# A change to a kernel

A Trainium2 kernel in Tile. Each change is traced through the code before it is run; then its result is given, and at the end why.

## The inputs

From the reference program:

~~~python
D_MODEL = 1024
BATCH = 1
SEQ = 256
DEPTH = 2
CTX_LEN = 256
GRID_W = 64
Q_BLOCK = 128
ROPE_THETA = 10000.0
NORM_EPS = 1e-6
HY_WIDTH = D_MODEL // 4
HY_SHORT = 3
HY_EMB = 33
HY_FILTER_HIDDEN = 64
HY_FAST_DECAY = 0.3
HY_SLOW_DECAY = 1.5
HY_DECAY_TARGET = 1e-2
DIFF_HEADS = 4
DIFF_WIDTH = D_MODEL // 4
DIFF_V_DIM = DIFF_WIDTH // DIFF_HEADS
DIFF_QK_DIM = DIFF_V_DIM // 2
GQA_HEAD_DIM = 64
GQA_WIDTH = D_MODEL // 2
GQA_HEADS = GQA_WIDTH // GQA_HEAD_DIM
GQA_KV_HEADS = GQA_HEADS // 4
GQA_REP = GQA_HEADS // GQA_KV_HEADS
MIX_WIDTH = HY_WIDTH + DIFF_WIDTH + GQA_WIDTH
OFF_DQ = 3 * HY_WIDTH
OFF_DK = OFF_DQ + 2 * DIFF_HEADS * DIFF_QK_DIM
OFF_DV = OFF_DK + 2 * DIFF_HEADS * DIFF_QK_DIM
OFF_GQ = OFF_DV + DIFF_WIDTH
OFF_GK = OFF_GQ + GQA_WIDTH
OFF_GV = OFF_GK + GQA_KV_HEADS * GQA_HEAD_DIM
IN_COLS = OFF_GV + GQA_KV_HEADS * GQA_HEAD_DIM
IN_SPLITS = [OFF_DQ, OFF_DK, OFF_DV, OFF_GQ, OFF_GK, OFF_GV]
D_FF = 256 * math.ceil(8 * D_MODEL / 3 / 256)
~~~

The reference program's inputs, by name, type and shape:

~~~text
x: float32 [1, 256, 1024]
c: float32 [1, 1024]
ctx: float32 [1, 256, 1024]
c_ctx: float32 [1024]
w_ada: float32 [2, 1024, 6144]
b_ada: float32 [2, 6144]
g_mix: float32 [2, 1024]
g_ffn: float32 [2, 1024]
w_in: float32 [2, 1024, 2304]
w_out: float32 [2, 1024, 1024]
hy_conv_w: float32 [2, 3, 768]
hy_conv_b: float32 [2, 768]
hy_w1: float32 [2, 33, 64]
hy_b1: float32 [2, 64]
hy_w2: float32 [2, 64, 64]
hy_b2: float32 [2, 64]
hy_w3: float32 [2, 64, 512]
hy_freq: float32 [2, 64]
hy_skip: float32 [2, 256]
diff_lq1: float32 [2, 32]
diff_lk1: float32 [2, 32]
diff_lq2: float32 [2, 32]
diff_lk2: float32 [2, 32]
diff_subln: float32 [2, 64]
gqa_qnorm: float32 [2, 64]
gqa_knorm: float32 [2, 64]
ffn_wg: float32 [1, 1024, 2816]
ffn_wu: float32 [1, 1024, 2816]
ffn_wd: float32 [1, 2816, 1024]
moe_router: float32 [1, 1024, 8]
moe_wg: float32 [1, 8, 1024, 3584]
moe_wu: float32 [1, 8, 1024, 3584]
moe_wd: float32 [1, 8, 3584, 1024]
g_final: float32 [1024]
~~~

## The kernel

This version passes the check below. Parts that the changes do not touch are left out, as marked.

~~~python
import math
from contextlib import ExitStack
import numpy as np
import concourse.bass as bass
import concourse.tile as tile
from concourse import mybir
from concourse._compat import with_exitstack
F32 = mybir.dt.float32
F32R = mybir.dt.float32r
I32 = mybir.dt.int32
AF = mybir.ActivationFunctionType
OP = mybir.AluOpType
AX = mybir.AxisListType
PSUM = bass.MemoryType.PSUM
D = 1024
KC = D // 128
SEQ = 256
DEPTH = 2
HY = 256
DFF = 2816
NE = 8
DFFE = 3584
EPS = 1e-6
DH, DQK, DV = 4, 32, 64
GH, GKV, GD = 8, 2, 64
OFF_DQ, OFF_DK, OFF_DV, OFF_GQ, OFF_GK = 768, 1024, 1280, 1536, 2048
R_CW, R_CB, R_SKIP, R_SUB, R_B1, R_B2, R_FREQ, R_GM, R_GF, R_BA = 0, 18, 24, 26, 27, 28, 29, 30, 38, 46
R_ALL = 94
MAGIC = 12582912.0
TWO_PI_HI = 6.28125
# ... lines 31 to 43 stand in the diff
    V, S, G, PE = nc.vector, nc.scalar, nc.gpsimd, nc.tensor
    def show(name, ap):
        if dbg is not None and name in dbg:
            nc.sync.dma_start(dbg[name], ap)
    def show4(name, aps):
        if dbg is not None and name in dbg:
            for t, ap in enumerate(aps):
                nc.sync.dma_start(dbg[name][:, t], ap)
    dr = ctx.enter_context(tc.tile_pool(name="spill", bufs=1, space=bass.MemoryType.DRAM))
    kq = ctx.enter_context(tc.tile_pool(name="keep", bufs=1))
    pa = ExitStack()
    kp = pa.enter_context(tc.tile_pool(name="consts", bufs=1))
    psum = pa.enter_context(tc.tile_pool(name="psum", bufs=2, space=PSUM))
    def bank(group, dt=F32):
        return psum.tile([128, 512], dt, name="ps" + group, tag=group, bufs=4 if group == "a" else 2)
    def run(g):
        for _ in g:
            pass
    def merge(*streams):
        done = [0] * len(streams)
        while True:
            left = [(done[j] / n, j) for j, (_, n) in enumerate(streams) if done[j] < n]
            if not left:
                break
            j = min(left)[1]
            next(streams[j][0], None)
            done[j] += 1
        for g, _ in streams:
# ... lines 72 to 75 left out
    def fr(ap):
        return ap.bitcast(F32)
# ... lines 78 to 84 left out
    identr = kq.tile([128, 128], F32R, name="identr")
    V.tensor_copy(identr, kc1[:, 0:128])
    nhalf = kq.tile([128, 16], F32, name="nhalf")
    V.memset(nhalf, -0.5)
    cst = kp.tile([128, KC, 32], F32, name="cst")
    V.memset(cst, 0.0)
    rT, gn, lam = [], [], []
    for i in range(DEPTH):
        rT.append(kp.tile([128, 128], F32, name=f"rT{i}"))
        ps = bank("t")
        PE.transpose(ps[:, 0:128], rows[:, i], ident)
# ... lines 96 to 100 left out
    def head_params():
        nc.sync.dma_start(vecs, I["p_vecs"].rearrange("(o l) c -> o l c", o=1).to_broadcast([128, 2, 256]))
        nc.sync.dma_start(rope, I["k_rope"].rearrange("(t p) c -> p t c", p=128))
        for i in range(DEPTH):
            V.tensor_scalar(vecs[:, i, 0:64], vecs[:, i, 0:64], -GD ** -0.5, None, op0=OP.mult)
            gn.append(vecs[:, i, 0:128].rearrange("p (a d) -> p a d", a=2))
            lam.append(kp.tile([128, 1], F32, name=f"lam{i}"))
# ... lines 108 to 116 left out
    def filters():
        with tc.tile_pool(name="flt", bufs=1) as fp:
# ... lines 119 to 132 left out
            for j in range(4):
# ... lines 134 to 136 left out
                S.activation(t[:, 0], raw, AF.Copy)
                G.tensor_sub(t[:, 1], raw, fr(t[:, 0]))
                dft.append(t)
                yield
            a = feat
            for w, r in ((w1.rearrange("k l n -> k (l n)"), R_B1), (w2, R_B2)):
                ps = bank("s")
                PE.matmul(ps[:, 0:256], w, a, start=True, stop=True)
                y = fp.tile([128, 256], F32, name="y", tag="hh")
                k = fp.tile([128, 256], F32, name="k", tag="hl")
# ... lines 147 to 149 left out
                G.tensor_scalar(k, k, MAGIC, None, op0=OP.subtract)
# ... lines 151 to 156 left out
            for i in range(DEPTH):
                o = slice(64 * i, 64 * i + 64)
                hd = []
                for t in range(2):
                    ps = bank("s")
                    PE.matmul(ps, a[o, 128 * t:128 * t + 128], w3[o], start=True, stop=True)
                    hd.append(fp.tile([128, 512], F32, name="hd", tag="hd", bufs=2))
                    V.tensor_mul(hd[t], ps, dec[:, t])
                    yield
                Hf[i] = dr.tile([128, 2, 2, 256], F32, name=f"hf{i}")
                for j in range(2):
# ... lines 168 to 173 left out
                    hh = fp.tile([128, 2, 256], F32R, name="hh", tag="hh")
                    hl = fp.tile([128, 2, 256], F32R, name="hl", tag="hl")
# ... lines 176 to 189 left out
    wp = pa.enter_context(tc.tile_pool(name="w", bufs=2))
    wk = pa.enter_context(tc.tile_pool(name="wk", bufs=2))
    up = pa.enter_context(tc.tile_pool(name="up", bufs=1))
    def wraw(src, a, b, pool=None, bufs=3):
        raw = (pool or wp).tile([128, a, b], F32, name="raw", tag="raw", bufs=bufs)
        nc.sync.dma_start(raw, src)
        return raw
    def wload(src, a, b, raw=None):
        raw = wraw(src, a, b) if raw is None else raw
        hi = wp.tile([128, a, b], F32R, name="whi", tag="whi")
        lo = wp.tile([128, a, b], F32R, name="wlo", tag="wlo")
# ... lines 201 to 203 left out
    def rows_k(w, c0, n, k0=0, k1=KC):
        return w[128 * k0:128 * k1, c0:c0 + n].rearrange("(k p) n -> p k n", p=128)
    def mm3(ps, l, r, first, last):
        PE.matmul(ps, l[0], r[0], start=first, stop=False)
        PE.matmul(ps, l[0], r[1], start=False, stop=False)
        PE.matmul(ps, l[1], r[0], start=False, stop=last)
    held, ada_tag = {}, ["t"]
# ... lines 211 to 225 left out
    def ada_cols(i, v, r=None, *pool, hbs=(0, 1)):
        yield from ada_part(i, v, *pool, hbs=hbs)
        adp = held.pop((i, v)) if 1 in hbs else held[i, v]
        ps = bank("t")
        k0, k1 = 4 * hbs[0], 4 * hbs[-1] + 4
# ... lines 231 to 252 left out
    def ada_sum(i, v, n, then, *args):
        acc = [wk.tile([128, D], F32, name="acc", tag="aTl" if s else "aTh") for s in range(n)]
        for k in range(KC):
            for hb in range(2):
                sl = slice(512 * hb, 512 * hb + 512)
                raw = wk.tile([128, 512], F32, name="raw", tag="t2k", bufs=4)
                c0 = D * v + 512 * hb
# ... lines 260 to 269 left out
    def sum_cols(i, v, acc, ones, r=None):
        n = len(acc)
        ps = bank("t")
# ... lines 273 to 293 left out
    def load_x(s):
        xs = [wk.tile([128, D], F32, name="xn", tag="aTl" if s else "aTh") for _ in range(2)]
# ... lines 296 to 298 left out
    def normed(H, s, xs=None):
        ss = wk.tile([128, 2, 2], F32, name="ss", tag="ss", bufs=2)
        rs = wk.tile([128, 2], F32, name="rs", tag="rs", bufs=2)
        if xs is None:
            srcs = H[2 * s:2 * s + 2]
            xs = [wk.tile([128, D], F32, name="xn", tag="aTl" if s else "aTh") for _ in range(2)]
        else:
            srcs = xs
        for hb in range(2):
            for t in range(2):
                sq = wk.tile([128, 512], F32, name="sq", tag="e", bufs=5)
# ... lines 310 to 317 left out
        ps = bank("ts"[k2 % 2])
# ... lines 319 to 333 left out
        for s, xs in enumerate(xss):
            for k2 in range(KC // 2):
                modulate(s, turn_x(xs, k2), k2, col_a, col_b, uh, ul)
    def xblock(u, w, c0, n, tiles, take, pst=None, done=0):
# ... lines 338 to 340 left out
        for k0 in range(done, KC, kc):
            hi, lo = wload(rows_k(w, c0, n, k0, k0 + kc), kc, n)
# ... lines 343 to 365 left out
    def evac(dst, src):
        evac_n[0] += 1
        if evac_n[0] % 2:
            S.activation(dst, src, AF.Copy)
        else:
            V.tensor_copy(dst, src)
# ... lines 372 to 383 left out
        ps = bank("t")
        for c in range(nk):
            PE.transpose(ps[:, 128 * c:128 * c + 128], a[:, 128 * c:128 * c + 128], ident)
        at = half_of("aTh")
# ... lines 388 to 403 left out
    def mixer(i, u, streams, pools, begun, first, extra):
# ... lines 405 to 408 left out
        def take_dqk(t, ps):
# ... lines 410 to 424 left out
            for g in range(0 if isq else 2, 4):
# ... lines 426 to 428 left out
                dst = (qT if g < 2 else kT)[:, 4 * (g % 2):4 * (g % 2) + 4, 128 * t:128 * t + 128]
# ... lines 430 to 497 left out
        def head_norm(src, nh, t, j):
            sq = wk.tile([128, nh, GD], F32, name="hsq", tag="t2k", bufs=4)
            ss = wk.tile([128, nh], F32, name="hss", tag=f"hss{j}", bufs=2)
# ... lines 501 to 512 left out
        def take_gq(g):
            def take(t, ps):
                r = head_norm(ps[:, 0:256].rearrange("p (h d) -> p h d", d=GD), 4, t, 0)
                st = wk.tile([128, 4, 2, GD], F32R, name="gst", tag="e", bufs=5)
                S.activation(st[:, :, 0], r, AF.Copy)
                V.tensor_sub(st[:, :, 1], r, fr(st[:, :, 0]))
                sf = st.rearrange("p h a d -> p h (a d)")
                ps = bank("t", F32R)
                for m in range(4):
                    PE.transpose(ps[:, 128 * m:128 * m + 128], sf[:, m], identr)
                evac(qg[0][:, 4 * g:4 * g + 4, 128 * t:128 * t + 128], fr(ps).rearrange("p (m q) -> p m q", q=128))
# ... lines 524 to 552 left out
        def hy_blocks():
            for grp in (2, 1, 0):
                pst = [bank("a") for _ in range(2)]
                for k0 in (0, 4):
                    hi, lo = wload(rows_k(w, 256 * grp, 256, k0, k0 + 4), 4, 256)
# ... lines 558 to 577 left out
        qg.append(ap_.tile([128, GH, ntok], F32R, name="qg", tag="X1"))
# ... lines 579 to 649 left out
                    t = [wk.tile([128, streams, 256], F32, name="pt", tag="t2k", bufs=4) for _ in range(2)]
# ... lines 651 to 674 left out
        def diff_norm():
            on = wk.tile([128, 4, 256], F32, name="on", tag="st", bufs=1)
            for t in range(nq):
                p3 = od[:, t].rearrange("p (h d) -> p h d", d=64)
                sq = wk.tile([128, DH, 64], F32, name="dsq", tag="t2k", bufs=4)
                ss = wk.tile([128, DH], F32, name="dss", tag="dss", bufs=2)
# ... lines 681 to 702 left out
    def project(y, w, nq, gate, H):
        for hb in range(2):
            pst = [bank("a") for _ in range(nq)]
            order = (4, 6, 2, 0)
            for k0 in order:
                hi, lo = wload(rows_k(w, 512 * hb, 512, k0, k0 + 2), 2, 512)
# ... lines 709 to 722 left out
    def dense_ffn(u, gate, H, ap_):
        FT = DFF // 128
        half = FT // 2
        for fh in range(2):
            hh = ap_.tile([128, half, 512], F32R, name="hh", tag="hh")
            hl = ap_.tile([128, half, 512], F32R, name="hl", tag="hl")
            for f0 in range(0, half, 2):
                nf = min(2, half - f0)
                c0 = 128 * (fh * half + f0)
                kc = 1024 // (128 * nf)
                pst = [(bank("a"), bank("a")) for _ in range(nf)]
                for k0 in range(0, KC, kc):
                    ws = [wload(rows_k(I[n][0], c0, 128 * nf, k0, k0 + kc), kc, 128 * nf)
                          for n in ("ffn_wg", "ffn_wu")]
                    for j in range(nf):
                        cs = slice(128 * j, 128 * j + 128)
                        for ps, w in zip(pst[j], ws):
                            for k in range(kc):
                                mm3(ps, (w[0][:, k, cs], w[1][:, k, cs]), (u[0][:, k0 + k], u[1][:, k0 + k]),
                                    k0 + k == 0, k0 + k == KC - 1)
                        yield
                for j in range(nf):
                    pg, pu = pst[j]
                    sg = wk.tile([128, 512], F32, name="sg", tag="t2k", bufs=4)
                    S.activation(sg, pg, AF.Silu)
                    V.tensor_mul(sg, sg, pu)
                    S.activation(hh[:, f0 + j], sg, AF.Copy)
                    V.tensor_sub(hl[:, f0 + j], sg, fr(hh[:, f0 + j]))
            for hb in range(2):
                pst = [bank(g) for g in "stst"]
                for f0 in range(0, half, 2):
                    nf = min(2, half - f0)
                    r0 = 128 * (fh * half + f0)
                    hi, lo = wload(I["ffn_wd"][0][r0:r0 + 128 * nf, 512 * hb:512 * hb + 512]
                                   .rearrange("(k p) n -> p k n", p=128), nf, 512)
                    for t in range(4):
                        tk = slice(128 * t, 128 * t + 128)
                        for j in range(nf):
                            mm3(pst[t], (hh[:, f0 + j, tk], hl[:, f0 + j, tk]), (hi[:, j], lo[:, j]),
                                f0 + j == 0, f0 + j == half - 1)
                    yield
                for t in range(4):
                    residual(pst[t], t, hb, gate[t // 2], H)
    def new_u():
        uh = up.tile([128, KC, 512], F32R, name="uh", tag="uh")
        ul = up.tile([128, KC, 512], F32R, name="ul", tag="ul")
        return uh, ul
    def gates(i, v, n, pool):
        gts = [pool.tile([128, D], F32, name="gt", tag=f"gt{s}") for s in range(n)]
# ... lines 772 to 774 left out
    def begin():
        pst = {t: bank("a") for t in range(4)}
        def products(ts, ws):
            for t in ts:
                tk = slice(128 * t, 128 * t + 128)
                for k in range(4):
                    hi, lo = [x[:, k % 2] for x in ws[k // 2]]
                    mm3(pst[t], (u[0][:, k, tk], u[1][:, k, tk]), (hi, lo), k == 0, False)
        ET = mybir.EngineType
        with tc.tile_pool(name="start", bufs=1) as stp, tc.manual_schedule(
                engines={ET.PE, ET.Activation, ET.DVE, ET.SP}):
# ... lines 786 to 795 left out
            raws = [wraw(rows_k(I["w_in"][0], OFF_DQ, 512, k0, k0 + 2), 2, 512) for k0 in (0, 2)]
# ... lines 797 to 812 left out
    H = hp = None
    for i in range(DEPTH):
        last = i == DEPTH - 1
        n = 1 if last else 2
        u = new_u()
        if H is None:
            begun = begin()
        else:
            norm_T(cols[i, 1], cols[i, 0], *u, [normed(H, s) for s in range(2)])
        show(f"u{i}", fr(u[0]))
        with ExitStack() as mx:
            def pools(name):
                return mx.enter_context(tc.tile_pool(name=f"{name}{i}", bufs=1))
            y = mixer(i, u, n, pools, begun if i == 0 else None, ((filters(), 18),) if i == 0 else (),
                      () if last else ((ada_cols(i, 3), AP + 1),
                                       (chain(ada_cols(i, 4, R_GF), ada_part(i, 2)), 2 * AP + 1)))
        if H is None:
            hp = ctx.enter_context(tc.tile_pool(name="res", bufs=1, side="right"))
            H = []
            for j, nm in enumerate(("x", "ctx")):
                h = hp.tile([128, 2, D], F32, name="H", tag=f"H{j}")
                S.dma_start(h, I[nm].rearrange("o (t p) d -> p (o t) d", p=128))
                H += [h[:, 0], h[:, 1]]
        with tc.tile_pool(name=f"prj{i}", bufs=1) as gp:
            gt = [held.pop((i, 2))] if last else gates(i, 2, n, gp)
            run(project(y, I["w_out"][i], 2 * n, gt, H))
        show4(f"h{i}", H)
        if not last:
            u = new_u()
            norm_T(cols[i, 4], cols[i, 3], *u, [normed(H, s) for s in range(2)])
            with tc.tile_pool(name="ffn", bufs=1) as fp:
                gt = [fp.tile([128, D], F32, name="gt", tag=f"gt{s}") for s in range(n)]
                for v in (2, 5):
                    held[i + 1, v] = wk.tile([128, D], F32, name="adp", tag="adp", bufs=2)
                ones = fp.tile([128, 128], F32, name="ones")
                G.memset(ones, 1.0)
                merge((dense_ffn(u, gt, H, fp), 2 * (21 + 12)),
                      (chain(ada_sum(i, 5, 2, sum_rows, ones, gt),
                             ada_sum(i + 1, 0, 2, sum_cols, ones), ada_sum(i + 1, 1, 2, sum_cols, ones, R_GM),
                             ada_sum(i + 1, 3, 1, sum_cols, ones), ada_sum(i + 1, 4, 1, sum_cols, ones, R_GF),
                             ada_sum(i + 1, 2, 1, sum_rows, ones, [held[i + 1, 2]]),
                             ada_sum(i + 1, 5, 1, sum_rows, ones, [held[i + 1, 5]])), 7 * (2 * KC + 1)))
            show4("hffn", H)
    i = DEPTH - 1
# ... lines 857 to 862 stand in the diff
    gtf = mr.tile([128, D], F32, name="gtf")
    with tc.tile_pool(name="route", bufs=1) as rp:
        krow = rp.tile([128, 392], F32, name="krow")
        S.dma_start(krow, I["k_row"].to_broadcast([128, 392]))
        jlt = krow[:, 0:64].rearrange("p (e j) -> p e j", j=8)
        rr = krow[:, 64:128].rearrange("p (r e) -> p r e", e=8)
        ee = krow[:, 128:192].rearrange("p (r e) -> p r e", e=8)
        capr = krow[:, 192:200]
        slot = krow[:, 200:392]
        ones = rp.tile([128, 128], F32, name="ones")
# ... lines 873 to 875 left out
        rw = rp.tile([128, KC, NE], F32, name="rw")
        S.dma_start(rw, I["moe_router"][0].rearrange("(k p) e -> p k e", p=128))
        rws = rp.tile([128, KC, 2, NE], F32R, name="rws")
        V.tensor_copy(rws[:, :, 0], rw)
        V.tensor_sub(rws[:, :, 1], rw, fr(rws[:, :, 0]))
        ps = bank("t")
        for k in range(KC):
            for a in range(2):
                PE.matmul(ps[0:16, 0:256], rws[:, k].rearrange("p a e -> p (a e)"), u[a][:, k, 0:256],
                          start=(k == 0 and a == 0), stop=(k == KC - 1 and a == 1))
        lt = rp.tile([16, 256], F32, name="lt")
        V.tensor_copy(lt, ps[0:16, 0:256])
        ps = bank("t")
        for t in range(2):
            PE.transpose(ps[:, 16 * t:16 * t + 16], lt[:, 128 * t:128 * t + 128], ident[0:16, 0:16])
        lp = rp.tile([128, 2, 2, NE], F32, name="lp")
        V.tensor_copy(lp.rearrange("p t a e -> p (t a e)"), ps[:, 0:32])
        lg = rp.tile([128, 2, NE], F32, name="lg")
        V.tensor_add(lg, lp[:, :, 0], lp[:, :, 1])
        S.activation(gtf, held.pop((i, 5)), AF.Copy)
        utok = [mr.tile([128, 2, D], F32R, name="utok", tag="hA", bufs=2), hp.tile([128, 2, D], F32R, name="utok", tag="H1")]
        for a in range(2):
            for t in range(2):
                for kh in range(2):
                    ps = bank("s", F32R)
                    for k in range(4):
                        PE.transpose(ps[:, 128 * k:128 * k + 128], u[a][:, 4 * kh + k, 128 * t:128 * t + 128], identr)
                    S.activation(utok[a][:, t, 512 * kh:512 * kh + 512], fr(ps), AF.Copy)
        def place(val, n, name):
            sh = [128, n, NE, NE]
            a = val[:, :, None, :].to_broadcast(sh)
            b = val[:, :, :, None].to_broadcast(sh)
            gt1 = rp.tile(sh, F32, name=name + "_gt")
            eq1 = rp.tile(sh, F32, name=name + "_eq")
            pl = rp.tile([128, n, NE], F32, name=name + "_pl")
            V.tensor_tensor(gt1, a, b, op=OP.is_gt)
            V.tensor_tensor(eq1, a, b, op=OP.is_equal)
            V.tensor_mul(eq1, eq1, jlt[:, None].to_broadcast(sh))
# ... lines 914 to 916 left out
        mask = rp.tile([128, 2, NE], F32, name="mask")
        V.tensor_scalar(mask, place(lg, 2, "l"), 2.0, None, op0=OP.is_lt)
        lm = rp.tile([128, 2], F32, name="lm")
        V.reduce_max(lm, lg, axis=AX.X)
        ge = rp.tile([128, 2, NE], F32, name="ge")
        V.tensor_sub(ge, lg, lm[:, :, None].to_broadcast([128, 2, NE]))
# ... lines 923 to 925 left out
        V.reduce_sum(gs, ge, axis=AX.X)
        V.reciprocal(gs, gs)
        gates_e = mr.tile([128, 2, NE], F32, name="gates_e")
        V.tensor_mul(gates_e, ge, gs[:, :, None].to_broadcast([128, 2, NE]))
        pc = bank("t")
        PE.matmul(pc[:, 0:8], ones, mask[:, 0], start=True, stop=False)
        PE.matmul(pc[:, 0:8], ones, mask[:, 1], start=False, stop=True)
        PE.matmul(pc[:, 8:16], tri, mask[:, 0], start=True, stop=True)
        PE.matmul(pc[:, 16:24], ones, mask[:, 0], start=True, stop=False)
        PE.matmul(pc[:, 16:24], tri, mask[:, 1], start=False, stop=True)
        cnt = rp.tile([128, 1, NE], F32, name="cnt")
        V.tensor_copy(cnt[:, 0], pc[:, 0:8])
        pos = rp.tile([128, 2, NE], F32, name="pos")
        V.scalar_tensor_tensor(pos, mask, -1000.0, pc[:, 8:24].rearrange("p (t e) -> p t e", e=8), op0=OP.mult,
                               op1=OP.add)
        perm = rp.tile([128, NE, NE], F32, name="perm")
        V.tensor_tensor(perm, place(cnt, 1, "c")[:, 0, None, :].to_broadcast([128, NE, NE]), rr, op=OP.is_equal)
        def permuted(val, n, dst):
            sh = [128, n, NE, NE]
            tmp = rp.tile(sh, F32, name="ptmp", bufs=2)
            V.tensor_mul(tmp, val[:, :, None, :].to_broadcast(sh), perm[:, None].to_broadcast(sh))
            V.reduce_sum(dst, tmp, axis=AX.X)
        cs = rp.tile([128, 1, NE], F32, name="cs")
        permuted(cnt, 1, cs)
        ov = rp.tile([128, NE], F32, name="ov")
        V.tensor_tensor(ov, cs[:, 0], capr, op=OP.is_gt)
        ctl = rp.tile([128, 9], F32, name="ctl")
        V.reduce_sum(ctl[:, 8:9], ov, axis=AX.X)
        et = rp.tile([128, NE, NE], F32, name="et")
        V.tensor_mul(et, perm, ee)
        V.reduce_sum(ctl[:, 0:8], et, axis=AX.X)
        ctli = mr.tile([128, 9], I32, name="ctli")
        V.tensor_copy(ctli, ctl)
        posr = rp.tile([128, 2, NE], F32, name="posr")
# ... lines 960 to 966 stand in the diff
                V.tensor_scalar(pick[:, t, c0:c0 + w], slot[:, b:b + w], posr[:, t, r:r + 1], None, op0=OP.is_equal)
    show("um", fr(utok[0]))
    show("gates", gates_e)
    pa.close()
    ids = {}
    def ex(r):
        if r not in ids:
            v = nc.values_load(ctli[0:1, r:r + 1], engines=[mybir.EngineType.SP], min_val=0, max_val=NE - 1)
            ids[r] = bass.ds(v, 1)
        return ids[r]
    pm = ctx.enter_context(ExitStack())
    rawp = pm.enter_context(tc.tile_pool(name="raws", bufs=RAW))
# ... lines 979 to 993 stand in the diff
    def mload(src, a, b):
        return split_w(load_raw(src, a, b), a, b)
    def wblock(w, e, r0, nr, c0, ncol):
        src = w[0][e, r0:r0 + nr, c0:c0 + ncol]
        return src.rearrange("o (k p) n -> p (o k) n", p=128)
# ... lines 999 to 1007 stand in the diff
    def drive(rounds):
        flat = [(n, s) for n, rnd in enumerate(rounds) for s in rnd]
        raws, tiles, ahead = {}, {}, [0, 0]
        def load(upto):
            while ahead[0] < min(upto, len(flat)):
                raws[ahead[0]] = load_raw(flat[ahead[0]][1][1](), *flat[ahead[0]][1][2])
                ahead[0] += 1
        def split(rnd):
            while ahead[1] < len(flat) and flat[ahead[1]][0] <= rnd:
                s = flat[ahead[1]][1]
                load(ahead[1] + 1)
                raw = raws.pop(ahead[1])
                tiles[ahead[1]] = (raw,) + (split_w(raw, *s[2]) if s[3] else ())
                ahead[1] += 1
        load(RAW)
        first_tokens()
        split(0)
        n = 0
        with tc.manual_schedule(engines={mybir.EngineType.PE}):
            for r, rnd in enumerate(rounds):
                split(r + 1)
                for i, s in enumerate(rnd):
                    if s[3]:
                        s[3](tiles[n + i])
                for i, s in enumerate(rnd):
                    if s[4]:
                        s[4](tiles[n + i])
                    tiles.pop(n + i)
                n += len(rnd)
                load(n + RAW)
                for fn, args in due.pop(now[0], []):
                    fn(*args)
                now[0] += 1
                if r == len(rounds) - 3:
                    fin.append(Final())
            while due:
# ... lines 1044 to 1102 stand in the diff
                        cs = slice(512 * h, 512 * h + 512)
# ... lines 1104 to 1129 stand in the diff
            if j == 0:
# ... lines 1131 to 1161 stand in the diff
                    src = hB[r, fb][:, c:c + 2]
                    S.activation(s[:, 0], src, AF.Copy)
# ... lines 1164 to 1222 stand in the diff
        g = gates_r[:, t, r:r + 1]
        if not fin:
            V.scalar_tensor_tensor(sl, o, g, sl, op0=OP.mult, op1=OP.add)
        else:
            with tc.issue_after(newest[0].ins):
# ... lines 1228 to 1244 stand in the diff
                V.tensor_add(o, o, part)
            S.activation(self.sq, o, AF.Square, accum_out=self.ss[:, t, hb:hb + 1])
            (V if hb else G).tensor_mul(o, o, self.gf[:, 512 * hb:512 * hb + 512])
            if hb == 1:
                o, ss = self.o[t], self.ss[:, t]
                V.tensor_add(ss[:, 2:3], ss[:, 0:1], ss[:, 1:2])
                V.tensor_scalar(ss[:, 2:3], ss[:, 2:3], 1.0 / D, EPS, op0=OP.mult, op1=OP.add)
                G.tensor_tensor(ss[:, 2:3], ss[:, 2:3], nhalf[:, 0:1], op=OP.pow)
                if t == 0:
                    V.tensor_scalar(o, o, ss[:, 2:3], None, op0=OP.mult)
                else:
# ... lines 1256 to 1271 stand in the diff
                nc.sync.dma_start(raw, ud[a][:, 4 * kh:4 * kh + 4])
# ... lines 1273 to 1283 stand in the diff
                        wt = mload(wblock(w, es, 512 * kh, 512, 256 * fb, 256), 4, 256)
                        for j in range(2):
                            cs_ = slice(128 * j, 128 * j + 128)
                            for k in range(4):
                                kk = 4 * kh + k
                                mm3(ps[j], (wt[0][:, k, cs_], wt[1][:, k, cs_]), (uT[0][:, kk], uT[1][:, kk]),
                                    kk == 0, kk == KC - 1)
                    for j in range(2):
                        sj = sg[:, 256 * j:256 * j + 256]
                        if a == 0:
                            S.activation(sj, ps[j], AF.Silu)
                        else:
                            V.tensor_mul(sj, sj, ps[j])
                            S.activation(hh[:, j], sj, AF.Copy)
                            V.tensor_sub(hl[:, j], sj, fr(hh[:, j]))
                for j in range(2):
                    wd = mload(wblock(WD, es, 256 * fb + 128 * j, 128, 0, D), 1, D)
                    for t in range(2):
                        tk = slice(128 * t, 128 * t + 128)
                        for hb in range(2):
                            hs = slice(512 * hb, 512 * hb + 512)
                            mm3(d[t][hb], (hh[:, j, tk], hl[:, j, tk]), (wd[0][:, 0, hs], wd[1][:, 0, hs]),
                                fb == 0 and j == 0, fb == DFFE // 256 - 1 and j == 1)
            for t in range(2):
                for hb in range(2):
                    sl = acc[0][:, t, 512 * hb:512 * hb + 512]
# ... lines 1310 to 1314 left out
def constants():
# ... lines 1316 to 1326 left out
    for hd in (DQK, GD):
        m = hd // 4
# ... lines 1329 to 1346 left out
    e, j = np.meshgrid(np.arange(NE), np.arange(NE), indexing="ij")
    k["k_row"] = np.concatenate([(j < e).ravel(), e.ravel(), j.ravel(), CAPS,
# ... lines 1349 to 1351 left out
def packed(a):
    rows = np.zeros((DEPTH, 128, 128), np.float32)
    for r, n in ((R_CW, "hy_conv_w"), (R_CB, "hy_conv_b"), (R_SKIP, "hy_skip"), (R_GM, "g_mix"), (R_GF, "g_ffn"),
                 (R_BA, "b_ada")):
        v = np.asarray(a[n]).reshape(DEPTH, -1, 128)
        rows[:, r:r + v.shape[1]] = v
# ... lines 1358 to 1367 left out
def kernel(**inputs):
# ... lines 1369 to 1371 left out
    arrays, I = {}, {}
# ... lines 1373 to 1375 left out
    for n, a in data.items():
        arrays[f"in_{n}_dram"] = a
        I[n] = nc.dram_tensor(f"in_{n}_dram", a.shape, mybir.dt.from_np(a.dtype), kind="ExternalInput").ap()
    out = nc.dram_tensor("out_0_dram", (1, SEQ, D), F32, kind="ExternalOutput").ap()
# ... lines 1380 to 1383 left out
~~~

## The check

Each version is built for the chip and then run in the instruction-level simulator with its race detector on. The run must end, and the outputs must be finite and agree with the reference within bounds. A version can fail by a data race, a semaphore race, a deadlock, NaN or inf, wrong values, a read of memory that it has not written, or a refusal by the build. The simulator fills memory that was never written with NaN and refuses most reads of bytes that still belong to an earlier tile. Tile gives a tile its slot at its first write; tiles of one tag take their slots in the order in which the code first writes them, while other ready work may be reordered; a deadlock over slots is found when the kernel is built. The race detector takes semaphore waits and drains, with what follows from them, as order. Queue order serves between TensorE's matmuls and transposes, except in the row-tile case below; on another engine it does not order a compute instruction's write after an earlier compute instruction's read, whatever the distance. It also counts as data races, when nothing orders them, two engines on one PSUM bank and 32-partition quadrant, reads included; two matmuls from different row tiles of one tiling mode into one bank and quadrant; and two Pool instructions in which different Q7 cores both read or both write the same 16 partitions, the cores being counted from each operand's start partition. A wait on an engine's compute instruction covers its earlier compute instructions. Most reads of SBUF or PSUM bytes last written under another tensor's name are refused, padding included.

## Change 1, to the kernel above

~~~diff
--- before.py
+++ after.py
@@ -31,13 +31,13 @@
 TWO_PI_MID = float(np.float32(2 * math.pi - 6.28125))
 TWO_PI_LO = float(np.float32(2 * math.pi - 6.28125 - np.float64(np.float32(2 * math.pi - 6.28125))))
 PI_SAFE = 3.1415925
-CAPS = [192, 160, 128, 128, 64, 64, 64, 32]
-COLS = [(0, 0, 0, "B"), (128, 1, 0, "B"), (256, 2, 0, "B"), (384, 3, 0, "B"), (512, 0, 128, "A"), (576, 4, 0, "A"),
-        (640, 5, 0, "A"), (704, 6, 0, "A"), (768, 1, 128, "C"), (800, 7, 0, "C")]
+CAPS = [192, 160, 96, 96, 64, 64, 64, 32]
+COLS = [(0, 0, 0, "B"), (128, 1, 0, "B"), (256, 0, 128, "A"), (320, 4, 0, "A"), (384, 5, 0, "A"), (448, 6, 0, "A"),
+        (512, 1, 128, "C"), (544, 2, 0, "C"), (576, 2, 32, "C"), (608, 2, 64, "C"), (640, 3, 0, "C"), (672, 3, 32, "C"),
+        (704, 3, 64, "C"), (736, 7, 0, "C")]
 WIDE = {"B": 128, "A": 64, "C": 32}
-RAW = 11
+RAW = 14
 UPS = [(0, 1024), (1024, 1024), (2048, 1024), (3072, 512)]
-COST = {"B": 1.39, "A": 0.87, "C": 0.44}
 @with_exitstack
 def trunk(ctx: ExitStack, tc: tile.TileContext, I, out, dbg=None):
     nc = tc.nc
@@ -857,6 +857,9 @@
     u = new_u()
     norm_T(cols[i, 4], cols[i, 3], *u, [normed(H, 0)])
     ud = [dr.tile([128, KC, 256], F32, name=f"ud{a}") for a in range(2)]
+    hd = dr.tile([128, 2, D], F32, name="hd")
+    for t in range(2):
+        S.dma_start(hd[:, t], H[t])
     for a in range(2):
         S.dma_start(ud[a], fr(u[a][:, :, 0:256]))
     mr = ctx.enter_context(tc.tile_pool(name="moer", bufs=1, side="right"))
@@ -960,7 +963,7 @@
         permuted(pos, 2, posr)
         gates_r = mr.tile([128, 2, NE], F32, name="gates_r")
         permuted(gates_e, 2, gates_r)
-        pick = mr.tile([128, 2, 832], F32R, name="pick")
+        pick = mr.tile([128, 2, 768], F32R, name="pick")
         for c0, r, b, kind in COLS:
             w = WIDE[kind]
             for t in range(2):
@@ -979,15 +982,15 @@
     mp = pm.enter_context(tc.tile_pool(name="moe", bufs=1))
     mps = pm.enter_context(tc.tile_pool(name="mps", bufs=4, space=PSUM))
     def mbank(tag, dt=F32):
-        return mps.tile([128, 512], dt, name="m" + tag, tag=tag, bufs={"b": 5, "a": 2, "q": 1}[tag])
+        return mps.tile([128, 512], dt, name="m" + tag, tag=tag, bufs={"b": 3, "a": 3, "q": 2}[tag])
     def load_raw(src, a, b):
         raw = rawp.tile([128, a, b], F32, name="raw", tag="raw")
         nc.sync.dma_start(raw, src)
         return raw
     newest = [None]
     def split_w(raw, a, b):
-        hi = mp.tile([128, a, b], F32R, name="whi", tag="whi", bufs=4)
-        lo = mp.tile([128, a, b], F32R, name="wlo", tag="wlo", bufs=4)
+        hi = mp.tile([128, a, b], F32R, name="whi", tag="whi", bufs=3)
+        lo = mp.tile([128, a, b], F32R, name="wlo", tag="wlo", bufs=3)
         S.activation(hi, raw, AF.Copy)
         newest[0] = V.tensor_sub(lo, raw, fr(hi))
         return hi, lo
@@ -999,9 +1002,14 @@
     WG, WU, WD = I["moe_wg"], I["moe_wu"], I["moe_wd"]
     NF = DFFE // 128
     xs, acc = {}, []
-    colof = {(kind, r): c0 for c0, r, _, kind in COLS}
-    parts = {r: [k for k in "BAC" if (k, r) in colof] for r in range(NE)}
-    hB, hA, half = {}, {}, {}
+    units = {r: [] for r in range(NE)}
+    for c0, r, _, kind in COLS:
+        u = units[r]
+        if kind == "C" and u and u[-1][0] == "C" and len(u[-1]) == 2:
+            u[-1] += (c0,)
+        else:
+            u.append((kind, c0))
+    hB, hF, half = {}, {}, {}
     now, due = [0], {}
     def after(n, fn, *args):
         due.setdefault(now[0] + n, []).append((fn, args))
@@ -1044,59 +1052,59 @@
                 now[0] = min(due)
                 for fn, args in due.pop(now[0]):
                     fn(*args)
-    def beside(main, others):
-        mean = (sum(s[0] for s in main) + sum(s[0] for s in others)) / (len(main) + len(others))
-        out, owed, j = [], 0.0, 0
-        for n in range(0, len(main), 2):
-            rnd = main[n:n + 2]
-            owed += sum(s[0] - mean for s in rnd)
-            left = len(main) - 60 - n
-            while j < len(others) and (owed >= 0 or len(others) - j > 2 * left):
-                owed -= mean - others[j][0]
-                rnd.append(others[j])
-                j += 1
-            out.append(rnd)
+    def beside(main, others, tail):
+        out, j, n = [], 0, len(main) // 2
+        for i in range(n):
+            upto = (i + 1) * (len(others) - tail) // n
+            out.append(main[2 * i:2 * i + 2] + others[j:upto])
+            j = upto
+        while j < len(others):
+            out.append(others[j:j + 4])
+            j += 4
         return out
-    def gather(tiles):
-        c0 = colof[tiles[0]]
-        whole = tiles[0][0] != "B"
-        n = sum(WIDE[t[0]] for t in tiles)
-        for t in tiles:
-            w = WIDE[t[0]]
-            xs[t] = mp.tile([128, KC, w], F32, name="xA", tag="x" + t[0], bufs={"A": 4, "C": 2}[t[0]]) if whole else mp.tile(
-                [128, KC, 2, w], F32R, name="xB", tag="xB", bufs=4)
+    def weave(*streams):
+        out, done = [], [0] * len(streams)
+        total = [sum(map(len, g)) * (1 if i else 0.8) for i, g in enumerate(streams)]
+        while any(streams):
+            j = min((done[j] / total[j], j) for j in range(len(streams)) if streams[j])[1]
+            g = streams[j].pop(0)
+            done[j] += len(g)
+            out += g
+        return out
+    def gather(c0, n, dst):
         for k in range(KC):
             ps = mbank("b")
             for a in range(2):
-                o = ps[:, 0:n] if whole else ps[:, n * a:n * a + n]
+                o = ps[:, n * a:n * a + n] if len(dst) > 1 else ps[:, 0:n]
                 for t in range(2):
                     PE.matmul(o, utok[a][:, t, 128 * k:128 * k + 128], pick[:, t, c0:c0 + n],
-                              start=(t == 0 and not (whole and a)), stop=(t == 1 and not (whole and not a)))
-            for t in tiles:
-                w, j = WIDE[t[0]], colof[t] - c0
-                if whole:
-                    evac(xs[t][:, k], ps[:, j:j + w])
-                else:
-                    evac(xs[t][:, k], ps.rearrange("p (a s) -> p a s", a=2)[:, :, j:j + w])
-    def mm_few(o, n, x, w, first, last):
-        s = x.shape[1]
-        for h in range(128 // s):
-            PE.matmul(o[s * h:s * h + s, 0:n], x, w[:, n * h:n * h + n], start=first, stop=last,
-                      tile_position=(0, s * h), skip_group_check=True)
+                              start=(t == 0 and (len(dst) > 1 or a == 0)), stop=(t == 1 and (len(dst) > 1 or a == 1)))
+            if len(dst) > 1:
+                for j, x in enumerate(dst):
+                    evac(x[:, k], ps.rearrange("p (a s) -> p a s", a=2)[:, :, 128 * j:128 * j + 128])
+            else:
+                evac(dst[0][:, k], ps[:, 0:n])
+    def mm_few(o, n, xs_, w, first, last):
+        for j, x in enumerate(xs_):
+            s = x.shape[1]
+            for h in range(128 // s):
+                PE.matmul(o[s * h:s * h + s, n * j:n * j + n], x, w[:, n * h:n * h + n], start=first, stop=last,
+                          tile_position=(0, s * h), skip_group_check=True)
     def products(r, dense, few, load, shape):
-        fns = [fn if any(k in parts[r] for k in ks) else None for fn, ks in ((dense, "B"), (few, "AC"))]
-        return sum(COST[k] for k in parts[r]), load, shape, *fns
+        fns = [fn if any((u[0] == "B") == (fn is dense) for u in units[r]) else None for fn in (dense, few)]
+        return r, load, shape, *fns
     def up(r, fb):
         bk = {}
         c0, width = UPS[fb]
         kn = 1024 // width
-        ring = "b" if "B" in parts[r] else "a"
+        ring = "b" if units[r][0][0] == "B" else "a"
         def step(j, k0):
             first, last = k0 == 0, k0 + kn == KC
             def dense(wt):
+                u = units[r][0]
                 if first:
-                    bk["B"] = [mbank(ring) for _ in range(width // 512)]
-                x, o = xs["B", r], bk["B"]
+                    bk[u] = [mbank(ring) for _ in range(width // 512)]
+                x, o = xs[u], bk[u]
                 for i in range(kn):
                     k = k0 + i
                     for h, oh in enumerate(o):
@@ -1104,26 +1112,27 @@
                         mm3(oh, (x[:, k, 0], x[:, k, 1]), (wt[1][:, i, cs], wt[2][:, i, cs]), first and i == 0,
                             last and i == kn - 1)
                 if last:
-                    after(0, activate, "B", r, fb, j, o)
+                    activate(u, r, fb, j, o)
             def few(wt):
-                kind = parts[r][-1]
-                if first:
-                    bk[kind] = [mbank(ring)]
-                x, o = xs[kind, r], bk[kind]
-                for i in range(kn):
-                    mm_few(o[0], width * WIDE[kind] // 128, x[:, k0 + i], wt[0][:, i], first and i == 0,
-                           last and i == kn - 1)
-                if last:
-                    after(0, activate, kind, r, fb, j, o)
+                for u in units[r]:
+                    if u[0] != "B":
+                        if first:
+                            bk[u] = [mbank(ring)]
+                        for i in range(kn):
+                            mm_few(bk[u][0], width * WIDE[u[0]] // 128, [x[:, k0 + i] for x in xs[u]], wt[0][:, i],
+                                   first and i == 0, last and i == kn - 1)
+                        if last:
+                            activate(u, r, fb, j, bk[u])
             return products(r, dense, few, lambda: wblock((WG, WU)[j], ex(r), 128 * k0, 128 * kn, c0, width),
                             (kn, width))
-        return [step(j, k0) for j in range(2) for k0 in range(0, KC, kn)]
-    def activate(kind, r, fb, j, o):
-        w = UPS[fb][1] * WIDE[kind] // 128
+        return [[step(j, k0) for j in range(2) for k0 in range(0, KC, kn)]]
+    def activate(u, r, fb, j, o):
+        w = UPS[fb][1] * WIDE[u[0]] // 128 * (len(u) - 1)
         if j == 0:
-            half[kind, r] = mp.tile([128, 1024], F32, name="sgB", tag="big", bufs=3) if kind == "B" else mp.tile(
-                [128, 512], F32, name="sgA", tag="sgA", bufs=2)
-        sg = half[kind, r]
+            n = 8 * WIDE[u[0]] * (len(u) - 1)
+            half[u] = mp.tile([128, n], F32, name="sg", tag={1024: "big", 512: "sgA", 256: "sgC"}[n],
+                              bufs=2 if n == 1024 else 3)
+        sg = half[u]
         for h, oh in enumerate(o):
             n = min(512, w - 512 * h)
             s = sg[:, 512 * h:512 * h + n]
@@ -1131,31 +1140,36 @@
                 S.activation(s, oh[:, 0:n], AF.Silu)
             else:
                 V.tensor_mul(s, s, oh[:, 0:n])
-                after(1 + h, turn, kind, r, fb, h, s)
-    def turn(kind, r, fb, h, s):
+                after(1 + h, turn, u, r, fb, h, s)
+    def turn(u, r, fb, h, s):
         q = mbank("q")
         n = s.shape[1] // 128
         for c in range(n):
             PE.transpose(q[:, 128 * c:128 * c + 128], s[:, 128 * c:128 * c + 128], ident)
-        f0, g = UPS[fb][0] // 128, 128 // WIDE[kind]
-        q4 = q[:, 0:128 * n].rearrange("p (c s) -> p c s", s=128)
-        if kind == "B":
-            if h == 0:
-                hB[r, fb] = mp.tile([128, 8, 128], F32, name="hB", tag="hB", bufs=4)
-            evac(hB[r, fb][:, 4 * h:4 * h + n], q4)
-        else:
-            if fb == 0:
-                hA[r] = mr.tile([128, NF, WIDE[kind]], F32, name="hA", tag="hA", bufs=2)
-            evac(hA[r][:, f0:f0 + g * n].rearrange("p (a c) s -> p c a s", a=g),
-                 q4.rearrange("p c (a s) -> p c a s", a=g))
+        w, m = WIDE[u[0]], len(u) - 1
+        f0, g, n = UPS[fb][0] // 128, 128 // w, n // m
+        for j in range(m):
+            q4 = q[:, 128 * n * j:128 * n * j + 128 * n].rearrange("p (c s) -> p c s", s=128)
+            if u[0] == "B":
+                if h == 0:
+                    hB[r, fb] = mp.tile([128, UPS[fb][1] // 128, 128], F32, name="hB", tag="hB" if fb < 3 else "hB3",
+                                        bufs=3 if fb < 3 else 1)
+                evac(hB[r, fb][:, 4 * h:4 * h + n], q4)
+            else:
+                if fb == 0 and j == 0:
+                    hF[u] = mr.tile([128, NF, m, w], F32, name="hF", tag="hA" if m * w == 64 else "hC",
+                                    bufs=2 if m * w == 64 else 3)
+                evac(hF[u][:, f0:f0 + g * n, j].rearrange("p (a c) s -> p c a s", a=g),
+                     q4.rearrange("p c (a s) -> p c a s", a=g))
     def down(r):
         o, cut = {}, {}
-        ring = "b" if "B" in parts[r] else "a"
+        ring = "b" if units[r][0][0] == "B" else "a"
         def step(f):
             first, last = f == 0, f == NF - 1
             def dense(wt):
+                u = units[r][0]
                 if first:
-                    o["B"] = [mbank(ring) for _ in range(2)]
+                    o[u] = [mbank(ring) for _ in range(2)]
                 fb, c = divmod(f, 8)
                 if f % 2 == 0:
                     s = mp.tile([128, 2, 2, 128], F32R, name="stB", tag="stB", bufs=2)
@@ -1164,59 +1178,69 @@
                     V.tensor_sub(s[:, 1], src, fr(s[:, 0]))
                     cut[0] = s
                 s = cut[0]
-                for h, oh in enumerate(o["B"]):
+                for h, oh in enumerate(o[u]):
                     cs = slice(512 * h, 512 * h + 512)
                     mm3(oh, (s[:, 0, f % 2], s[:, 1, f % 2]), (wt[1][:, 0, cs], wt[2][:, 0, cs]), first, last)
-                if last and parts[r] == ["B"]:
-                    after(0, finish, r, o)
+                if last:
+                    take(u, o[u])
             def few(wt):
-                kind = parts[r][-1]
-                if first:
-                    o[kind] = [mbank(ring)]
-                mm_few(o[kind][0], 8 * WIDE[kind], hA[r][:, f], wt[0][:, 0], first, last)
+                for u in units[r]:
+                    if u[0] != "B":
+                        if first:
+                            o[u] = [mbank(ring)]
+                        mm_few(o[u][0], 8 * WIDE[u[0]], [hF[u][:, f, j] for j in range(len(u) - 1)], wt[0][:, 0],
+                               first, last)
+                        if last:
+                            take(u, o[u])
                 if last:
-                    after(0, finish, r, o)
+                    after(0, finish, r)
             return products(r, dense, few, lambda: wblock(WD, ex(r), 128 * f, 128, 0, D), (1, D))
-        return [step(f) for f in range(NF)]
-    def finish(r, o):
-        ys, pt = {}, {}
-        for kind in parts[r]:
-            ys[kind] = []
-            for ob in o[kind]:
-                n = min(512, 8 * WIDE[kind])
-                y = mp.tile([128, 2, 512], F32R, name="y" + kind, tag="big", bufs=3)[:, :, 0:n]
-                S.activation(y[:, 0], ob[:, 0:n], AF.Copy)
-                V.tensor_sub(y[:, 1], ob[:, 0:n], fr(y[:, 0]))
-                ys[kind].append(y)
-            c0, w = colof[kind, r], WIDE[kind]
-            if kind == "B":
-                pds = [pick[:, t, c0:c0 + 128] for t in range(2)]
-            else:
-                g = 128 // w
-                pd = mp.tile([128, 2, g, w], F32R, name="pd", tag="pt")
-                G.tensor_copy(pd, fr(pick[:, :, None, c0:c0 + w]).to_broadcast([128, 2, g, w]))
-                pds = [pd[:, t].rearrange("p a s -> p (a s)") for t in range(2)]
-            q = mbank("q", F32R)
-            for t in range(2):
-                PE.transpose(q[:, 128 * t:128 * t + 128], pds[t], identr)
-            p = mp.tile([128, 2, 128], F32R, name="pt" + kind, tag="pt" + kind)
-            evac(p, fr(q[:, 0:256]).rearrange("p (t s) -> p t s", s=128))
-            pt[kind] = p
-        n = 256 if "C" in parts[r] else 512
+        return [[step(f) for f in range(NF)]]
+    ys = {}
+    def take(u, o):
+        ys[u] = []
+        n = min(512, 8 * WIDE[u[0]] * (len(u) - 1))
+        for ob in o:
+            tag = "big" if u[0] == "B" else "yA" if n == 512 else "yC"
+            y = mp.tile([128, 2, n], F32R, name="y" + u[0], tag=tag, bufs=1 if tag == "yA" else 2)
+            S.activation(y[:, 0], ob[:, 0:n], AF.Copy)
+            V.tensor_sub(y[:, 1], ob[:, 0:n], fr(y[:, 0]))
+            ys[u].append(y)
+    def finish(r):
+        pt = {}
+        for u in units[r]:
+            w = WIDE[u[0]]
+            for j, c0 in enumerate(u[1:]):
+                if u[0] == "B":
+                    pds = [pick[:, t, c0:c0 + 128] for t in range(2)]
+                else:
+                    g = 128 // w
+                    pd = mp.tile([128, 2, g, w], F32R, name="pd", tag="pt")
+                    G.tensor_copy(pd, fr(pick[:, :, None, c0:c0 + w]).to_broadcast([128, 2, g, w]))
+                    pds = [pd[:, t].rearrange("p a s -> p (a s)") for t in range(2)]
+                q = mbank("q", F32R)
+                for t in range(2):
+                    PE.transpose(q[:, 128 * t:128 * t + 128], pds[t], identr)
+                p = mp.tile([128, 2, 128], F32R, name="pt" + u[0], tag="ptF", bufs=4)
+                evac(p, fr(q[:, 0:256]).rearrange("p (t s) -> p t s", s=128))
+                pt[u, j] = p
+        n = 256 if any(u[0] == "C" for u in units[r]) else 512
         for j, (c0, t) in enumerate((c0, t) for c0 in range(0, D, n) for t in range(2)):
-            after(1 + j, scatter, r, t, c0, n, ys, pt)
+            after(1 + j * n // 512, scatter, r, t, c0, n, pt)
     fin = []
-    def scatter(r, t, c0, n, ys, pt):
+    def scatter(r, t, c0, n, pt):
         o = mbank("q")[:, 0:n]
         ops = []
-        for kind in parts[r]:
-            w = WIDE[kind]
-            for a in range(2):
-                if kind == "B":
-                    ops.append((pt[kind][:, t], ys[kind][c0 // 512][:, a, c0 % 512:c0 % 512 + n]))
-                else:
-                    q, i = divmod(c0, 8 * w)
-                    ops.append((pt[kind][w * q:w * q + w, t], ys[kind][0][w * q:w * q + w, a, i:i + n]))
+        for u in units[r]:
+            w = WIDE[u[0]]
+            for j in range(len(u) - 1):
+                for a in range(2):
+                    if u[0] == "B":
+                        ops.append((pt[u, j][:, t], ys[u][c0 // 512][:, a, c0 % 512:c0 % 512 + n]))
+                    else:
+                        q, i = divmod(c0, 8 * w)
+                        i += 8 * w * j
+                        ops.append((pt[u, j][w * q:w * q + w, t], ys[u][0][w * q:w * q + w, a, i:i + n]))
         for j, (l, m) in enumerate(ops):
             PE.matmul(o, l, m, start=(j == 0), stop=(j == len(ops) - 1))
         sl = acc[0][:, t, c0:c0 + n]
@@ -1228,17 +1252,21 @@
                 V.scalar_tensor_tensor(sl, o, g, gtf[:, c0:c0 + n], op0=OP.mult, op1=OP.mult)
                 fin[0].add(t, c0 // 512, sl)
     def whole(r):
-        return [s for fb in range(len(UPS)) for s in up(r, fb)] + down(r)
+        return [g for fb in range(len(UPS)) for g in up(r, fb)] + down(r)
+    def flat(groups):
+        return [s for g in groups for s in g]
     class Final:
         def __init__(self):
-            self.gf = mp.tile([128, D], F32, name="gf", tag="xB", bufs=4)
+            self.gf = mp.tile([128, D], F32, name="gf", tag="xB")
             nc.sync.dma_start(self.gf, I["g_final"].rearrange("(o d) -> o d", o=1).to_broadcast([128, D]))
-            self.o = [mp.tile([128, D], F32, name="fo", tag="xB", bufs=4) for _ in range(2)]
-            self.sq = mp.tile([128, 512], F32, name="fsq", tag="sgA", bufs=2)
+            fo = hp.tile([128, 2, D], F32, name="fo", tag="H0")
+            nc.sync.dma_start(fo, hd)
+            self.o = [fo[:, t] for t in range(2)]
+            self.sq = mp.tile([128, 512], F32, name="fsq", tag="sgA", bufs=3)
             self.ss = mp.tile([128, 2, 3], F32, name="fss", tag="pt")
             for t in range(2):
-                G.tensor_mul(self.o[t], acc[0][:, t], gtf)
-                G.tensor_add(self.o[t], self.o[t], H[t])
+                G.tensor_mul(acc[0][:, t], acc[0][:, t], gtf)
+                G.tensor_add(self.o[t], self.o[t], acc[0][:, t])
         def add(self, t, hb, part=None):
             o = self.o[t][:, 512 * hb:512 * hb + 512]
             if part is not None:
@@ -1256,16 +1284,23 @@
                     S.activation(o, o, AF.Copy, scale=ss[:, 2:3])
                 nc.sync.dma_start(out[0, 128 * t:128 * t + 128], o)
     def first_tokens():
-        gather([("B", 0), ("B", 1)])
-        gather([k for k in colof if k[0] != "B"])
-        gather([("B", 2), ("B", 3)])
+        xB = [mp.tile([128, KC, 2, 128], F32R, name="xB", tag="xB"),
+              hp.tile([128, KC, 2, 128], F32R, name="xB", tag="H0")]
+        gather(0, 256, xB)
+        xF = mp.tile([128, KC, 512], F32, name="xF", tag="xF")
+        gather(256, 512, [xF])
+        for r in range(NE):
+            for u in units[r]:
+                w = WIDE[u[0]]
+                xs[u] = xB[u[1] // 128] if u[0] == "B" else [xF[:, :, c0 - 256:c0 - 256 + w] for c0 in u[1:]]
         acc.append(hp.tile([128, 2, D], F32, name="acc", tag="H1"))
         G.memset(acc[0], 0.0)
-    drive(beside([s for r in range(4) for s in whole(r)], [s for r in range(4, 8) for s in whole(r)]))
+    drive(beside(flat(whole(1) + whole(0)), weave(whole(7), whole(2) + whole(3)) + flat(whole(4) + whole(5) + whole(6)),
+                 8))
     flag = nc.values_load(ctli[0:1, 8:9], min_val=0, max_val=NE)
     with tc.If(flag > 0):
         G.memset(acc[0], 0.0)
-        uT = [mp.tile([128, KC, 256], F32R, name=f"uT{a}", tag="xB", bufs=4) for a in range(2)]
+        uT = [mp.tile([128, KC, 256], F32R, name=f"uT{a}", tag=("xB", "xF")[a]) for a in range(2)]
         for a in range(2):
             for kh in range(2):
                 raw = rawp.tile([128, 4, 256], F32, name="raw", tag="raw")
@@ -1273,11 +1308,11 @@
                 S.activation(uT[a][:, 4 * kh:4 * kh + 4], raw, AF.Copy)
         for e in range(NE):
             es = slice(e, e + 1)
-            d = [[mbank("b") for _ in range(2)] for _ in range(2)]
+            d = [[mbank("b"), mbank("ba"[t])] for t in range(2)]
             for fb in range(DFFE // 256):
-                hh = mp.tile([128, 2, 256], F32R, name="hh", tag="big", bufs=3)
-                hl = mp.tile([128, 2, 256], F32R, name="hl", tag="big", bufs=3)
-                sg = mp.tile([128, 512], F32, name="sgf", tag="sgA", bufs=2)
+                hh = mp.tile([128, 2, 256], F32R, name="hh", tag="big", bufs=2)
+                hl = mp.tile([128, 2, 256], F32R, name="hl", tag="big", bufs=2)
+                sg = mp.tile([128, 512], F32, name="sgf", tag="sgA", bufs=3)
                 for a, w in enumerate((WG, WU)):
                     ps = [mbank("a")[:, 0:256] for _ in range(2)]
                     for kh in range(2):
~~~

### Trace

1. The diff, hunk by hunk.
 - Constants: `CAPS` 128,128 become 96,96; `COLS` has 14 entries over 768 columns; `RAW` goes from 11 to 14; `COST` is removed.
 - `hd`: a new DRAM tile holding `H[0]`, `H[1]`.
 - `pick` shrinks to 768 columns.
 - PSUM rings become b 3, a 3, q 2; `whi`/`wlo` go to 3 slots each.
 - `units` replaces `colof`/`parts`.
 - `beside`, `weave`, `gather` and `mm_few` are new or rewritten, the last with a list of operands side by side in one bank.
 - `up`, `activate`, `turn`, `down`: tags sgC, hB3, hC.
 - `take`, `finish`, `scatter`: tags yA, yC, ptF.
 - `Final`: `gf` in xB, `fo` in H0 loaded from `hd`.
 - `first_tokens`: xB in mp and H0, xF.
 - The `drive` call has a new order with tail 8; the fallback uses new banks and tags.

2. Columns. B at 0 and 128; A at 256, 320, 384, 448; C from 512 to 736+32 = 768, matching `pick` and the 512-wide second gather. Each expert's slots: 0 has 128+64 = 192, 1 has 128+32 = 160, 2 and 3 have 3×32 = 96, then 64, 64, 64, 32. These equal `CAPS`. No gap.

3. `units`. Expert 2 sees 544, then 576 joins because `len(u[-1]) == 2`, then 608 meets a length of 3 and is appended. The result is `[("C",544,576), ("C",608)]`, and expert 3 has the same form. The name `u` now shadows the pair of norm tiles; the printed lines have already used that pair for `ud`, the matmul with `rws` and `utok`, and later functions bind their own `u`.

4. PSUM and SBUF space. 3+3+2 = 8 banks of one bank each. mp in bytes: xB 8192, xF 16384, whi+wlo 24576, big 8192, sgA 6144, sgC 3072, hB 12288, hB3 2048, stB 4096, yA 4096, yC 4096, pt 1024, ptF 4096, in all 98304. Raw adds 57344, hp 16384, and mr about 37500 (gtf 4096, hA 16384, hC 10752, pick 6144, small ones). The sum is about 209500, plus `identr` and the left-out constants, against the about 208 KiB that the Trainium skill calls usable. It is tight, but the printed tiles fit; the remaining constants are in left-out lines.

5. Slots and deadlock. Does any ring need more banks than it has? Expert 1 holds two b banks (dense, width 1024) and one for C: 3 of 3. At the next `j`, each bank is released by the `activate` already issued. Experts 2 and 3 hold two of the three a banks. `weave` moves whole groups, so two `up` calls never interleave on ring a. No cycle appears in the printed order.

6. H0 reuse. xB[1] is first written under H0 after `hd` has been copied out and `norm_T` is done; Tile's release of the `H` tile waits for those readers. `fo` then takes H0 after expert 1's last read of xB[1], and the DMA from `hd` writes all 2×1024 columns before `add`. `gf` takes xB after expert 0's ups. These close on tile tracking.

7. `mm_few` with two operands. For u = ("C",544,576), s = 32 and width 1024 give n = 1024·32//128 = 256. The lines are `for j, x in enumerate(xs_)` around `PE.matmul(o[s * h:s * h + s, n * j:n * j + n], x, ..., start=first, stop=last, ...)`. Does the second start disturb the first group? At k = 0, with first true:
 - j=0, h=0..3 writes columns 0:256 in quadrants 0..3, each with start.
 - j=1, h=0..3 writes columns 256:512 in the same bank and quadrants, each with start again.
 The PSUM page of the Trainium skill says a first-flag matmul clears the written bits over the whole 2 KiB bank in the quadrants it writes, bits and not data. So after j=1 the bits for columns 0:256 are clear in all four quadrants.

8. The following trips. At k = 1 first is false. j=0 writes 0:256 without the flag, finds clear bits and overwrites: the k=0 product is lost. j=1 finds its bits set and adds. From k = 2 to 7 both add. At the end columns 0:256 hold the sum over k = 1..7 only, seven eighths of the contraction, while columns 256:512 are complete. `skip_group_check=True` is passed, so that check does not apply here. All values are finite.

9. Extent. In fb=3, kn = 2 and n = 128; the flag is set for i = 0 of k0 = 0, with the same loss. In `down` the call `mm_few(o[u][0], 8 * WIDE[u[0]], [hF[u][:, f, j] ...])` has n = 256 and first at f = 0, so f = 0 is lost for j = 0. This hits slots 0..31 of experts 2 and 3, the third and fourth most loaded, hence up to 64 token assignments. The other experts pass one-element lists.

10. `gather` for contrast: each `a` group of the dense form starts and stops before the next begins, and a later clear of bits leaves finished data alone. That place closes.

11. Final timing. Each expert has 3·16+8 = 56 up steps and 28 down steps, 84 in all. `main` is 168 steps, 84 rounds; `others` is 504, of which 496 go beside and 8 form two rounds of 4. There are 86 rounds, and `if r == len(rounds) - 3` fires after round 83. In that round expert 0's f = 27 schedules `finish(0)` through `after(0, ...)`, which queues scatters for 84 to 87. Do those run with `fin` set? Yes: `fin.append(Final())` comes just after round 83's due list.

12. Consequence. Expert 6 finishes in round 85 and queues scatters for 86 to 89, also with `fin` set. The fin branch has no condition on the expert, so `fin[0].add` runs twice for each (t, hb). At 86 expert 0's (t=0, hb=1) normalises all of `o` and sends it out; expert 6 then adds its part to the normalised row, multiplies by `gf` again and normalises a second time. Rows routed to expert 6 get norm(h)+p in place of h+p under the last norm. This too is finite and wrong.

13. Row tiles in `scatter`. For experts 2 and 3, q = c0//256 is the same for every op in one bank, so all use one row tile. No new cross-row-tile pair appears.

14. Weighing. Step 7 follows from program order of TensorE on every schedule, and step 11 from plain counting; both end in finite, wrong output. The only rival met earlier is the tight space sum, which the printed tiles satisfy. The forecast is a run that ends and disagrees with the reference.

Verdict before the run: it gives wrong values (chance of passing: 3 in 100).

### Result

The version deadlocked.

~~~text
DeadlockException: Deadlock detected!
Tile ptC_13575 (needed by I-13576, InstTensorCopy from kernel.py::371) is waiting for a slot of tag 'ptF' of pool 'moe' (bufs=4); all of that tag's slots are held by ptB_13437, ptC_13444, ptC_13561, ptC_13568.
Tile pd_15489 (needed by I-15490, InstTensorCopy from kernel.py::1219) is waiting for a slot of tag 'pt' of pool 'moe' (bufs=1); all of that tag's slots are held by pd_14515.
Tile whi_13661 (needed by I-13663, InstActivation from kernel.py::994) is waiting for a slot of tag 'whi' (without tag= or offset=, a tile's tag is its name) of pool 'moe' (bufs=3); all of that tag's slots are held by whi_13577, whi_13581, whi_13657.
Tile raw_13665 (needed by I-13666, InstDMACopy from kernel.py::988) is waiting for a slot of tag 'raw' (without tag= or offset=, a tile's tag is its name) of pool 'raws' (bufs=14); all of that tag's slots are held by raw_13532, raw_13534, raw_13536, raw_13538, raw_13540, raw_13542, raw_13585, raw_13587, raw_13617, raw_13619, raw_13621, raw_13623, raw_13625, raw_13627.
Tile gf_16228 (needed by I-16229, InstDMACopy from kernel.py::1261) is waiting for a slot of tag 'xB' of pool 'moe' (bufs=1); all of that tag's slots are held by xB_8367.
If the tiles on a line above must be live at the same time, raise bufs= for their tag or give some of them another tag.
  line 1415, in kernel: with tile.TileContext(nc) as tc:
~~~

## Trying a fix

`ptF` has 4 slots: ptB_13437 and ptC_13444 are expert 1's, ptC_13561, ptC_13568 and the waiting ptC_13575 expert 3's. With tail 8, expert 1 ends in round 41 and scatters in 42 to 45; weave position 252 ends expert 3 in round 42. PE order is manual, so the fifth tile waits for scatters queued behind it. The changed `drive` order set this off. A repair must end expert 3 no earlier than round 45 or add a slot; space is tight. Tail 36 does the former. It also ends expert 0's scatters (87) before `Final` (90) and expert 6's `take` (92), curing steps 11 and 12 and a like wait on the single `yA` slot and on `pt`. Step 7's second start goes too.

~~~diff
--- before.py
+++ after.py
@@ -1089,5 +1089,5 @@
             s = x.shape[1]
             for h in range(128 // s):
-                PE.matmul(o[s * h:s * h + s, n * j:n * j + n], x, w[:, n * h:n * h + n], start=first, stop=last,
+                PE.matmul(o[s * h:s * h + s, n * j:n * j + n], x, w[:, n * h:n * h + n], start=first and j == 0, stop=last,
                           tile_position=(0, s * h), skip_group_check=True)
     def products(r, dense, few, load, shape):
@@ -1297,5 +1297,5 @@
         G.memset(acc[0], 0.0)
     drive(beside(flat(whole(1) + whole(0)), weave(whole(7), whole(2) + whole(3)) + flat(whole(4) + whole(5) + whole(6)),
-                 8))
+                 36))
     flag = nc.values_load(ctli[0:1, 8:9], min_val=0, max_val=NE)
     with tc.If(flag > 0):
~~~

Expert 3 now ends in round 45, its `finish` queued behind expert 1's last scatters, so at most three `ptF` tiles are live. Expert 6 is alone under `fin`, and one start per quadrant leaves both column halves to accumulate. No space is added. The risk is another ring that the longer tail shifts; recounts of `hC`, `sgC`, `yC` and `big` fit with no slot spare in some. The left-out constants and fallback lines remain unseen, and the SBUF total is tight. Chance of passing: 72 in 100.

The patched version passed the check.

The pass confirms that the deadlock is gone and the outputs agree; the patched version was not run on a chip. Neither hunk was tested alone. The patch cures the fault for the check. Its price is that 36 light steps, not 8, now run after the dense ones. "A repair must end expert 3 no earlier than round 45 or add a slot" is too strict: `finish(3)` could also be queued later, and an end in round 44 would do by the rule below, since expert 1's last scatters, in round 45, stand before expert 3's first (not run). The line with `tag="ptF", bufs=4` was another place to mend this wait, but a fifth slot alone would leave the two cycles at the end of the drive that the hindsight names.

## Why change 1 failed

The code and the message give the rule: with PE held in code order by `tc.manual_schedule`, a ring must hold every tile whose readers stand behind the first use of the newest one. Before the change each kind had its own ring, `tag="pt" + kind`, and no expert took two tiles of one kind, so an expert never needed a second slot while its own scatters were still to come. The joint ring `ptF` and the three-column experts ended that. Expert 3's first scatters, in round 43, read its third tile, and they stand on PE before expert 1's scatters of rounds 44 and 45, which must run before a slot comes free.

The written bits have their own rule, from the PSUM page of the Trainium skill: a matmul with the first flag clears the bits of the whole bank in the quadrants it writes. Operands side by side in one bank whose groups are open at the same time can therefore have only one start per quadrant, on the first matmul issued there.

On a chip. The build stops while the instructions are being ordered, so no program exists and nothing reaches a chip.

On a chip. The build stops while the instructions are being ordered, so no program exists and nothing reaches a chip.

The trace in hindsight. Step 5 declared "No cycle appears in the printed order" after counting only PSUM rings; step 4 summed `ptF` as 4096 bytes without asking how many tiles live at once. Counting rounds for experts 1 and 3, as step 11 did for expert 0, would have shown the overlap.

Steps 7 to 9 found a real fault by the skill page's rule, but the build stops earlier. The patched version removes it with `start=first and j == 0`. Steps 11 and 12 hold in their count of rounds (not run).

Step 12 missed two further cycles (not run). `fss`, first written in round 84 and needed by expert 6's own scatters, shared the one-slot tag `pt` with expert 6's `pd`, on which those scatters depend. Expert 6's `yA` tile, read in round 86, waited for expert 0's, read until round 87. The longer tail removes both. So step 12's "finite and wrong" was false for this build, and so was step 14, which named the space sum as the only rival and forecast a run that ends.

To carry over. When a change puts several experts' tiles on one ring and delays their readers by rounds, count the tiles alive when two finishes fall within that delay. Check every such tag against an engine held in code order, in SBUF as well as PSUM.
